# A change to a kernel

A Trainium2 kernel in raw Bass. Each change is traced through the code before it is run; then its result is given, and at the end why.

## The inputs

From the reference program:

~~~python
D_MODEL = 1024
BATCH = 1
SEQ = 256
DEPTH = 2
GRID_W = 64
N_Q_HEADS = 8
N_KV_HEADS = 2
HEAD_DIM = 64
Q_BLOCK = 128
ROPE_THETA = 10000.0
ATTN_WIDTH = N_Q_HEADS * HEAD_DIM
KV_WIDTH = N_KV_HEADS * HEAD_DIM
SGU_GROUPS = 8
SGU_WIDTH = 512
SGU_GROUP_DIM = SGU_WIDTH // SGU_GROUPS
SGU_CHUNK = 128
Q_END = ATTN_WIDTH
K_END = Q_END + KV_WIDTH
V_END = K_END + KV_WIDTH
Z_END = V_END + 2 * SGU_WIDTH
GA_END = Z_END + D_MODEL
IN_COLS = GA_END + D_MODEL
N_EXPERTS = 64
TOP_K = 8
N_GROUPS = 8
TOPK_GROUPS = 4
EXPERT_FF = 256
SHARED_FF = 256
ROUTED_SCALE = 2.5
MOE_BLOCK = 128
ALPHA = (2 * DEPTH) ** 0.25
BETA = (8 * DEPTH) ** -0.25
CTX_LEN = 256
N_MIXERS = 2
N_ATT = (DEPTH + 1) // 2
N_RWKV = DEPTH // 2
ATT_Q_HEADS = D_MODEL // HEAD_DIM
ATT_KV_HEADS = ATT_Q_HEADS // 4
ATT_GROUP = ATT_Q_HEADS // ATT_KV_HEADS
WINDOW = 128
BLOCK = 128
ROPE_BASE = 10000.0
RWKV_HEADS = D_MODEL // HEAD_DIM
DECAY_LORA = 64
ICLR_LORA = 64
GATE_LORA = 128
D_FF = 4 * D_MODEL
def setup_inputs(seed=0):
    out = dict(first_inputs(seed))
    for name, value in second_inputs(seed + 1).items():
        if name != "x":
            out[name + "_2"] = value
    return out
def setup_inputs(seed=0):
    import zlib
    import numpy as np
    out = dict(_drawn_inputs(seed))
    spreads = {}
    factors = {'q_scale': 8.0,
     'k_scale': 8.0,
     'sgu_ln_g': 8.0,
     'sgu_ln_b': 8.0,
     'b_spatial': 8.0,
     'w_branch_a': 2.785,
     'att_q_gain_2': 8.0,
     'att_k_gain_2': 8.0,
     'att_sink_2': 8.0,
     'rwkv_w1_2': 5.009,
     'rwkv_w2_2': 4.826,
     'rwkv_gn_g_2': 2.769,
     'rwkv_gn_b_2': 28.036}
    for name, (base, spread) in spreads.items():
        noise = np.random.default_rng([zlib.crc32(name.encode()), seed]).standard_normal(out[name].shape)
        drawn = base * np.exp(spread * noise) if base else spread * noise
        out[name] = jnp.asarray(drawn.astype(out[name].dtype))
    for name, factor in factors.items():
        out[name] = (out[name] * factor).astype(out[name].dtype)
    return out
~~~

## The kernel

This version passes the check below. Parts that the changes do not touch are left out, as marked.

~~~python
import math
from itertools import chain, groupby
from contextlib import ExitStack
import numpy as np
import concourse.bass as bass
from concourse import mybir
from concourse.alu_op_type import AluOpType as ALU
ACT = mybir.ActivationFunctionType
F32 = mybir.dt.float32
F32R = mybir.dt.float32r
AX = mybir.AxisListType.X
ALPHA = 4.0 ** 0.25
NRING = 5
# ... lines 14 to 34 left out
ARENA = 35144
EXPM05 = math.exp(-0.5)
class Values:
# ... lines 38 to 41 left out
    def last(self, *keys):
# ... lines 43 to 45 left out
        self.sem, self.at, self.n = sem, at, 0
# ... lines 47 to 57 left out
        self.tiles, self.of = tiles, {}
        self.restart()
    def restart(self):
        self.freed, self.turn, self.among = [() for _ in self.tiles], 0, range(8)
    def take(self, key, *freed):
        i = self.among[self.turn % len(self.among)]
        self.turn += 1
        return self.hold(i, key, *freed)
    def hold(self, i, key, *freed):
        old, self.freed[i], self.of[key] = self.freed[i], freed, self.tiles[i]
        return self.tiles[i], old
class Slots:
    def __init__(self, tiles, places, landed):
        self.places, self.tiles, self.landed, self.of, self.at = places, tiles, landed, {}, {}
        self.restart()
    def restart(self):
        self.used, self.turn, self.size = [() for _ in self.tiles], 0, NRING
    def take(self, key, used):
        i = self.turn % self.size
        self.turn = i + 1
        old, self.used[i], self.of[key], self.at[key] = self.used[i], used, self.tiles[i], self.places[i]
        return i, self.tiles[i], old
# ... lines 80 to 90 left out
        self.e, self.done = e, done
# ... lines 92 to 99 left out
class VectorSteps:
    def __init__(self, e, done):
        self.e, self.done = e, done
    def tt(self, out, a, b, op, key=None):
        self.e.wait_ge(*self.done.now())
        self.e.tensor_tensor(out, a, b, op).then_inc(*self.done(key))
    def stt(self, out, a, s, b, op0, op1, key=None):
        self.e.wait_ge(*self.done.now())
        self.e.scalar_tensor_tensor(out, a, s, b, op0, op1).then_inc(*self.done(key))
# ... lines 109 to 117 left out
    def rcp(self, out, a, key=None):
        self.e.wait_ge(*self.done.now())
        self.e.reciprocal(out, a).then_inc(*self.done(key))
# ... lines 121 to 138 left out
    def scan(self, out, a, b, key=None):
# ... lines 140 to 148 left out
    ins = None
    for i, (a, b) in enumerate(pairs):
        ins = pe.matmul(out, a, b, start=start and i == 0, stop=stop and i == len(pairs) - 1)
    return ins
def program(nc, D, out):
    ctx = ExitStack()
    with ctx:
        def sb(name, n):
            return ctx.enter_context(nc.sbuf_tensor(name, [128, n], F32))
        at = Values()
# ... lines 159 to 164 left out
        arena = sb("arena", ARENA + NRING * 2048)
# ... lines 166 to 181 left out
        flags = ctx.enter_context(nc.sbuf_tensor("flags", [128, 320], mybir.dt.int32))
        psum = Banks([ctx.enter_context(nc.psum_tensor(f"ps{i}", [128, 512], F32)) for i in range(8)])
        over_pe = signal("pe_over")
        over_act = signal("act_over")
        over_dve = signal("dve_over")
        over_landed = [signal(f"over_landed{l}") for l in range(2)]
        made = signal("pe_made")
        acted = signal("act_did")
        formed = signal("dve_did")
        filled = signal("pool_did")
# ... lines 192 to 198 stand in the diff
        VO = D["voff"]
        rw, rb, ltri, tri = (routing[:, i:j] for i, j in ((0, 512), (512, 576), (576, 640), (640, 832)))
        gate = [gates[:, 0:1024], gates[:, 1024:2048]]
        cr = condr[:, :].rearrange("p (k c) -> p k c", k=8)
        mv2 = mod2[:, :].rearrange("p (l v k s) -> p l v k s", l=2, v=6, k=8)
        XC = gates
        X = [XS[:, :].rearrange("p (k t) -> p k t", k=8), XC[:, :].rearrange("p (k t) -> p k t", k=8)]
        scanm = rw
        def vec(name, n=8):
            o = VO[name]
            return vecs[:, o:o + n]
        def keep_warm(pe, b, n):
            for _ in range(n):
                pe.matmul(b[:, 0:256], ident[:, :], condr[:, 0:256], start=True, stop=True)
        def carve(o, *sizes, end=ARENA):
            parts = []
            for n in sizes:
                parts.append(arena[:, o:o + n])
# ... lines 217 to 219 left out
        def load(sp, key, used, src, parts=None, also=()):
            i, tile, old = weights.take(key, [used, *also])
# ... lines 222 to 228 left out
        def freed(pe, old):
            for key in old:
                reach(pe, *at[key])
        def reach(pe, sem, n):
            if reached.get(sem, 0) < n:
                pe.wait_ge(sem, n)
                reached[sem] = n
        VECTORS = [(0, v) for v in range(6)] + [(1, v) for v in range(6)]
        FROM = (2, 8, 12)
        partial = [arena[:, ARENA - (NAHEAD + 1) * 2048 + i * 1024:ARENA - (NAHEAD + 1) * 2048 + i * 1024 + 1024] for i in range(2)]
# ... lines 239 to 247 left out
        def partial_dve(dve, do, n):
# ... lines 249 to 252 left out
            for k in (2 * q, 2 * q + 1):
# ... lines 254 to 256 left out
                else:
                    do.stt(a, src, cond[:, k:k + 1], a, ALU.mult, ALU.add, ("summed", n) if k % 2 else None)
        def sums_of_partial_pe(pe, u):
# ... lines 260 to 262 left out
            if v in (2, 5):
                for h in range(2):
                    b, old = psum.take(("mod sums", u, h), ("mod added", u, h))
                    freed(pe, old)
                    ins = pe.matmul(b[:, :], ones[:, :], a[:, h * 512:h * 512 + 512], start=True, stop=True)
            else:
                b, old = psum.take(("mod sums", u, 0), ("mod added", u, 0))
# ... lines 270 to 273 left out
        def mods_dve(dve, do, u):
            l, v = VECTORS[u]
            dve.wait_ge(*at["mod sums", u])
            if v in (2, 5):
                dve.wait_ge(*at["gate bias", l, v])
                for h in range(2):
                    dst = gate[v // 3][:, h * 512:h * 512 + 512]
                    do.tt(dst, psum.of["mod sums", u, h][:, :], dst, ALU.add, ("mod added", u, h))
            else:
                o = l * 32 + {0: 0, 1: 1, 3: 2, 4: 3}[v] * 8
                do.stt(mod1[:, o:o + 8], psum.of["mod sums", u, 0][:, 0:8], 1.0 if v in (1, 4) else 0.0,
                       vecs[:, VO[f"b_ada{l}"] + o - l * 32:VO[f"b_ada{l}"] + o - l * 32 + 8], ALU.add, ALU.add,
                       ("mod added", u, 0))
# ... lines 287 to 289 left out
        later = [[arena[:, 25120 + i * 2048 + c * 1024:26144 + i * 2048 + c * 1024] for c in range(2)] for i in range(2)]
# ... lines 291 to 299 left out
        def later_dve(dve, do, i):
            for m in range(len(LATER_AT)):
                if LATER_AT[m] == i:
# ... lines 303 to 306 left out
                    for k in (2 * q, 2 * q + 1):
                        src = piece[:, k % 2 * 1024:k % 2 * 1024 + 1024]
                        for c in range(2):
# ... lines 310 to 312 left out
                            else:
                                do.stt(a, src, f, a, ALU.mult, ALU.add, ("later summed", m) if k % 2 and c else None)
# ... lines 315 to 362 left out
        def mods(blk, l, *vs):
            return at.last(*[("mod", blk, l, v, 3) for v in vs])
# ... lines 365 to 389 left out
        def dve_pump(dve):
# ... lines 391 to 396 left out
            def closes(n, blk, l, v, q):
# ... lines 398 to 404 left out
                do.stt(mod2[:, o:o + 4].rearrange("p (c s) -> p c s", c=2), tmp, 0.0, bc(vecs[:, bo:bo + 2], 2, 2),
# ... lines 406 to 410 left out
        def turned_pe(pe, l, which, ready):
# ... lines 412 to 415 left out
            if l or which:
                keep_warm(pe, psum.of["turned", l, which, 0], 7 if which else 22)
# ... lines 418 to 474 left out
        class Heads:
# ... lines 476 to 487 left out
            def order(self):
                late, back = [], []
                def used(h, g):
# ... lines 491 to 673 left out
        def mixer_pool(pool, l):
# ... lines 675 to 677 left out
            pool.dma_start(rw, D["router_w"][l]).then_inc(*tables["router"](None, 16))
            pool.dma_start(rb, D["router_b"][l].partition_broadcast(128)).then_inc(*tables["router"](("router", l), 16))
            for dst, src in ((M.gain, D["qk_gain"][l].partition_broadcast(128)), (M.tabs, D["rope1"]),
# ... lines 681 to 684 left out
                pool.dma_start(dst, src).then_inc(*tables["mixer"](("mixer", l), 16) if dst is M.ws else tables["mixer"](None, 16))
        def gate_bias(pool, l, v):
            if l:
                ended(pool, ("mixer" if v == 2 else "moe", 0), "dve")
            pool.dma_start(gate[v // 3], D["b_gate"][l][(v // 3) * 1024:(v // 3) * 1024 + 1024].partition_broadcast(128)) \
                .then_inc(*tables[f"gate_bias_{v}"](("gate bias", l, v), 16))
# ... lines 691 to 965 left out
        def moe_pool(pool, l):
            ended(pool, ("mixer", l), "pe", "act", "dve")
            pool.dma_start(E.order, D["order"]).then_inc(*tables["order"](("order", l), 16))
            pool.dma_start(E.lg, D["ln2_g"][l].partition_broadcast(128)).then_inc(*tables["moe"](None, 16))
            pool.dma_start(E.lb, D["ln2_b"][l].partition_broadcast(128)).then_inc(*tables["moe"](("moe", l), 16))
# ... lines 971 to 995 left out
        def moe_pe(pe, l):
# ... lines 997 to 1079 left out
            for p, new, Q, ks in rounds(l):
                if new is not None:
                    ws = [[weights.of[name, l, e] for name in ("w_gate", "w_up")] for e in places_of(new)]
# ... lines 1083 to 1109 left out
                if new is not None:
# ... lines 1111 to 1116 left out
                    hidden(0, "w_gate").then_inc(*made(("gate", l, new)))
# ... lines 1118 to 1134 left out
                if new is not None:
                    hidden(1, "w_up").then_inc(*made(("up", l, new)))
# ... lines 1137 to 1183 left out
                def add(nh):
# ... lines 1185 to 1190 left out
                    ins.then_inc(*made(("added", l, p, nh)))
# ... lines 1192 to 1201 left out
        def moe_act(act, l):
# ... lines 1203 to 1212 left out
            act.wait_ge(*at["shared gate", l])
# ... lines 1214 to 1224 left out
            for p, new, Q, ks in rounds(l):
                if p >= 0:
                    act.wait_ge(*at["st out", l, p])
                    for nh in range(2):
                        act.wait_ge(*at["yd", l, p, nh])
                        if p:
                            act.wait_ge(*at["added", l, p - 1, nh])
                        do.act(E.YH[:, nh * 512:nh * 512 + 512], psum.of["yd", l, p, nh][:, :], ACT.Copy,
                               ("yh", l, p, nh), scale=E.ws[p % 2])
                if new is not None:
                    act.wait_ge(*at["up", l, new])
# ... lines 1236 to 1254 left out
        def moe_dve(dve, l):
# ... lines 1256 to 1266 left out
            both = E.HX[:, 512:768].rearrange("p (g r c) -> p g r c", g=16, r=2)
# ... lines 1268 to 1318 left out
            dve.wait_ge(*at["order", l])
# ... lines 1320 to 1348 left out
            for p, new, Q, ks in rounds(l):
# ... lines 1350 to 1377 left out
                if new == SHARE:
                    dve.wait_ge(*at["shared a", l])
                    dve.wait_ge(*at["shared up", l])
# ... lines 1381 to 1397 left out
            dve.wait_ge(*at["added", l, NR - 1, 0])
            gated(0, 0)
            dve.wait_ge(*at["added", l, NR - 1, 1])
# ... lines 1401 to 1442 left out
        def eighths_act(act, do, key, l, which, streams, m, added):
            for k in range(8):
                act.wait_ge(*at[*added, k])
# ... lines 1446 to 1611 left out
        def b_heads():
            return Heads("att", [1] * 16 + [2] * 16,
# ... lines 1614 to 1618 left out
                         lambda G: B.ov[:, G % 2 * 4:G % 2 * 4 + 4, B.first(8 * G) * 256:B.first(8 * G) * 256 + 256], B.mk, B.sk,
                         lambda h: 0 if h in OUT_AT else 1)
        def attention_pool(pool):
            ended(pool, ("moe", 1), "pe")
            pool.dma_start(B.gain, D["gain2"].partition_broadcast(128)).then_inc(*tables["attention"](None, 16))
            pool.dma_start(B.tabs, D["rope2"]).then_inc(*tables["attention"](None, 16))
            pool.dma_start(B.mask, D["mask"]).then_inc(*tables["attention"](None, 16))
            pool.dma_start(B.sk, D["sink"].partition_broadcast(128)).then_inc(*tables["attention"]("attention", 16))
# ... lines 1627 to 1643 left out
        def turning_pe(pe, s, src, warm=0):
            sv = src.rearrange("p (t n) -> p t n", t=2)
            for k2 in range(4):
                b, old = psum.take(("columns", s, k2), ("columns out", s, k2))
                freed(pe, old)
                if k2 == 0 and warm:
                    keep_warm(pe, b, warm)
# ... lines 1651 to 1657 left out
        def attention_pe(pe, pump):
# ... lines 1659 to 1688 left out
            keep_warm(pe, b, 6)
            for a in (6, 7):
                reach(pe, *at["qkT 2 out", a])
            def projected(mt, s, *done):
                w = weights.of["w_o", mt // 2].rearrange("p (k c) -> p k c", k=8)
                reach(pe, *at["w_o", mt // 2])
                b, old = psum.take(("attended", mt, s), ("attention added", mt, *done))
# ... lines 1696 to 1699 left out
            def context_out(h):
                if h in OUT_AT:
                    for G in range(2):
                        for i in range(2):
                            reach(pe, *at["att", "back out", G, i])
                    projected(h - OUT_AT[0], 1, "context")
            attend_pe(pe, pump, b_heads(), context_out)
            for G in range(4):
                for i in range(2):
                    reach(pe, *at["att", "back out", G, i])
# ... lines 1710 to 1739 left out
        def attention_dve(dve, pump):
# ... lines 1741 to 1761 left out
            for i, t in BLOCKS:
# ... lines 1763 to 1777 left out
                do.rcp(ss, ss)
# ... lines 1779 to 1785 left out
            def context_added(h):
                mt = h - OUT_AT[0] - 1
                if 0 <= mt < 8:
                    x = X[1][:, mt, :]
                    dve.wait_ge(*at["attended", mt, 1])
                    do.stt(x, psum.of["attended", mt, 1][:, 0:256], mv2[:, 0, 2, mt, 1:2], x, ALU.mult, ALU.add,
                           ("attention added", mt, "context"))
            attend_dve(dve, pump, b_heads(), context_added)
            for mt in range(8):
                dve.wait_ge(*at["attended", mt, 0])
                add_gated(do, 0, 0, mt, psum.of["attended", mt, 0], 1, ("attention added", mt))
            end("attention", "dve", formed)
        class ScanMemory:
            def __init__(self):
                r, k_, kk, b_, sg0, sg1, vT, z0, z1, self.cs, self.bo, self.kvec = carve(
                    0, *[2048] * 7, 512, 512, 1088, 128, 8)
                self.base = 7 * 2048 + 1024 + 1088 + 128 + 8
# ... lines 1803 to 1805 left out
                xg, xx, aT, mixa, mixb, mixc, kd, lo0, lo1, s0, s1, self.rows, self.R1 = carve(
                    self.base, *[2048] * 7, *[256] * 4, 512, 256)
                mixv, self.AB = carve(self.base + 18480 - 2048, 2048, 16)
                self.xx, self.aT, self.xg = v8(xx), v8(aT), v8(xg)
                self.mixed = v8(mixa), v8(mixb), v8(mixc), v8(mixv)
                self.sq = self.r, self.mixed[0]
                self.Rs = stage[:, 256:512], self.R1
                self.h, self.shift = X[1], (self.r, self.xx)
                self.low = lo0, lo1
                self.Y = self.sg
                self.kd = v8(kd)
                self.SG = s0, s1
                self.rec, self.mix0 = v8(tiles[3]), v8(tiles[4])
                self.G = [self.r, v8(tiles[4])]
# ... lines 1820 to 1825 stand in the diff
        class ScanBuffers:
            def __init__(self, d):
                (AR, BK, C, Ep, pc, GB, GK, GL0, GL1, Xn, Xt, Y, BN, KN, VN) = carve(
                    R.base + d * 9240, 1024, 1024, 512, 520, 16, 1024, 1024, *[512] * 8)
                self.AR, self.BK, self.GB, self.GK = (
                    a.rearrange("p (a e t) -> p a e t", a=8, e=2) for a in (AR, BK, GB, GK))
                self.GL = [v8(GL0), v8(GL1)]
                self.Xn, self.Xt, self.Y, self.C = (v8(a) for a in (Xn, Xt, Y, C))
                self.BKN, self.VU = [v8(BN), v8(KN)], [v8(VN), self.C]
                self.T, self.U1 = self.GL[0], self.Xn
# ... lines 1836 to 1843 left out
        def rwkv_pool(pool):
            ended(pool, ("mlp", 0), "pe", "act", "dve")
            pool.dma_start(R.cs, D["scan_c"]).then_inc(*tables["scan"](None, 16))
            pool.dma_start(R.bo, D["blockones"]).then_inc(*tables["scan"](None, 16))
            pool.dma_start(tri[:, 0:160], D["heads"]).then_inc(*tables["scan"]("scan", 16))
            pool.wait_ge(*at["scan"])
# ... lines 1850 to 1862 left out
        def features_sp(sp, s):
# ... lines 1864 to 1869 left out
            load(sp, ("a2", s), ("up a", s, 0, 3), D["a2"])
            load(sp, ("w1", s), ("low w", s), D["w1"])
            load(sp, ("w2", s), ("up w", s, 1, 3), D["w2"])
            if s == 0:
                for d in range(2):
                    load(sp, ("g1", d), ("gate low", d), D["g1"][d])
                    load(sp, ("g2", d), ("gate up", d, 3), D["g2"][d])
# ... lines 1877 to 1895 left out
        def features_pe(pe, s):
# ... lines 1897 to 1899 left out
            def lora(name, src, m, n, low, nd):
# ... lines 1901 to 1908 left out
                if name == "w":
                    b, old = psum.take(("up w", s, 0, 0), ("up w out", s, 0, 1))
                    freed(pe, old)
                    keep_warm(pe, b, 2)
                reach(pe, *at["low " + name + " out", s])
                for d in range(nd):
                    for q in range(4):
                        if (name, d, q) != ("w", 0, 0):
                            b, old = psum.take(("up " + name, s, d, q), ("up " + name + " out", s, d, 2 * q + 1))
# ... lines 1918 to 1922 left out
                        ins.then_inc(*made(("up " + name, s, d, q)))
# ... lines 1924 to 1927 left out
            reach(pe, *at["scan"])
# ... lines 1929 to 1934 left out
            for d in lora("w", R.mixed[2], 3, 128, R.low[0], 2):
                if d == 0:
                    spread_pe(pe, ("kk", s), R.rows, ("kk inverse", s), 0 if s else 7)
            if s == 0:
                for d in range(2):
                    w = weights.of["g1", d][:, 0:1024].rearrange("p (k c) -> p k c", k=8)
                    b, old = psum.take(("gate low", d), ("gate low out", d))
# ... lines 1942 to 1944 left out
                    group(pe, b[:, 0:256], [(w[:, k, :], R.xg[:, k, :]) for k in range(8)]).then_inc(*made(("gate low", d)))
                for d in range(2):
                    w = weights.of["g2", d]
                    reach(pe, *at["g2", d])
                    reach(pe, *at["gate low out", d])
                    for q in range(4):
                        b, old = psum.take(("gate up", d, q), ("gate up out", d, q))
# ... lines 1952 to 1956 left out
                        ins.then_inc(*made(("gate up", d, q)))
            end(("features", s), "pe", made)
        def head_sum(pe, b, k, src):
            j = 32 * (k % 4)
            return pe.matmul(b[j:j + 32, k // 4 * 256:k // 4 * 256 + 256], tri[:, 0:32], src[:, k, :], start=True, stop=True)
        def spread_pe(pe, key, rows, ready, warm=0):
            for j in range(4):
                _, old = psum.take((key, "spread", j), (key, "spread out", j))
                freed(pe, old)
            keep_warm(pe, psum.of[key, "spread", 0], warm)
            reach(pe, *at[ready])
            for h in range(2):
                for j in range(4):
                    ins = pe.matmul(psum.of[key, "spread", j][:, h * 256:h * 256 + 256], tri[32 * j:32 * j + 32, 32:160],
                                    rows[32 * j:32 * j + 32, h * 256:h * 256 + 256], start=True, stop=True)
                    if h:
                        ins.then_inc(*made((key, "spread", j)))
        def spread_dve(dve, do, key, dst, done=None):
            for j in range(4):
                dve.wait_ge(*at[key, "spread", j])
                do.tt(dst[:, j:8:4, :], dst[:, j:8:4, :], psum.of[key, "spread", j][:, :].rearrange("p (c t) -> p c t", c=2),
                      ALU.mult, (key, "spread out", j))
        def sums_pe(pe, key, src, ready):
            reach(pe, *at["scan"])
# ... lines 1981 to 1987 left out
        def features_act(act, s, before):
            do, key = ScalarSteps(act, acted), ("scan", s)
            if s == 1:
                eighths_act(act, do, key, 1, 0, [1], R, ("mlp added", 0, 1))
# ... lines 1992 to 1998 left out
            def lora(name, n, func, low, bias_of, outs):
                act.wait_ge(*at["low " + name, s])
                do.act(low[0:n, :], psum.of["low " + name, s][0:n, 0:256], func, ("low " + name + " out", s))
                for d, dst in enumerate(outs):
                    for q in range(4):
                        act.wait_ge(*at["up " + name, s, d, q])
                        for c in range(2):
                            mt = 2 * q + c
                            do.act(dst[:, mt, :], psum.of["up " + name, s, d, q][:, c * 256:c * 256 + 256], ACT.Sigmoid,
                                   ("up " + name + " out", s, d, mt), bias=bias_of(d)[:, mt:mt + 1])
            wide(1, R.k, range(4))
            lora("a", 64, ACT.Copy, R.low[1], lambda d: vec("a0"), [R.aT])
            act.wait_ge(*at["kk sums", s])
            do.act(R.rows, psum.of["kk sums", s][:, :], ACT.Sqrt, ("kk root", s))
            lora("w", 128, ACT.Tanh, R.low[0], lambda d: vec(f"w0_{d}"), R.sg)
            if s == 0:
                for d in range(2):
                    act.wait_ge(*at["gate low", d])
                    do.act(R.SG[d], psum.of["gate low", d][:, 0:256], ACT.Sigmoid, ("gate low out", d))
                for d in range(2):
                    for q in range(4):
                        act.wait_ge(*at["gate up", d, q])
                        do.cp(R.G[d][:, 2 * q:2 * q + 2, :], halves_of(("gate up", d, q)), ("gate up out", d, q))
# ... lines 2022 to 2030 left out
        def decays_dve(dve, s, d):
            do, sg = VectorSteps(dve, formed), R.sg[d].rearrange("p k t -> p (k t)")
            dve.wait_ge(*at["up w out", s, d, 7])
            for q in range(4):
                f = slice(q * 512, q * 512 + 512)
                do.scan(sg[:, f], scanm, sg[:, f])
                yield
        def shift_dve(do, s):
# ... lines 2039 to 2042 left out
            do.stt(xx, xx, 0.5, h, ALU.mult, ALU.subtract, ("shifted", s))
        def mix(do, s, m, dst):
            mu = vec(f"mu{m}")
            m = {0: 0, 1: 3, 2: 1, 3: 2, 4: 4, 5: 5}[m]
            for k in range(8):
                do.stt(dst[:, k, :], R.shift[s][:, k, :], mu[:, k:k + 1], R.h[:, k, :], ALU.mult, ALU.add, ("mix", s, m, k))
# ... lines 2049 to 2051 left out
        def context_dve(dve, do):
            do.ts(R.kvec, vec("k_a"), -1.0, 1.0, ALU.mult, ALU.add)
# ... lines 2054 to 2057 left out
            eighths_dve(dve, do, ("scan", 1), 1, 0, [1], R)
            dve.wait_ge(*at[("scan", 1), "normed", 1, 7])
            shift_dve(do, 1)
            mixtures(do, 1)
        def features_dve(dve, s, before):
            do, key = VectorSteps(dve, formed), ("scan", s)
# ... lines 2064 to 2081 left out
            for h in range(2):
                f = slice(4 * h, 4 * h + 4)
                dve.wait_ge(*at["up a out", s, 0, 4 * h + 3])
# ... lines 2085 to 2105 left out
        def steps(s, d):
            order = list(chunks(d))
# ... lines 2108 to 2121 left out
        def scan_pe(pe, s, d):
# ... lines 2123 to 2159 left out
            def read(y, G, away):
# ... lines 2161 to 2183 left out
            for j, c, z, _ in steps(s, d):
# ... lines 2185 to 2218 left out
                for lev in range(1, 5):
# ... lines 2220 to 2224 left out
                    if (s, d, j) == (0, 0, 3):
# ... lines 2226 to 2231 left out
                        ins.then_inc(*made(("bonus", lev - 1)))
# ... lines 2233 to 2260 left out
                last, = alternate(by_state(t))
                last.then_inc(*made(key("t")))
# ... lines 2263 to 2266 left out
                last, = alternate(heads(b, m.Xt, m.T, cross=True))
                last.then_inc(*made(key("u1")))
# ... lines 2269 to 2272 left out
                last, = alternate(heads(b, m.GL[1], m.U1, cross=True))
                last.then_inc(*made(key("w")))
                yield
                if s == 0:
                    y = two_banks("y")
                    last, = alternate(read(y, m.GK, False))
                    last.then_inc(*made(key("y values")))
                b = bank(key("u"), key("u out", 0), key("u out", 1))
                reach(pe, *at[key("w out")])
                last, = alternate(heads(b, m.Xt, m.T, cross=True))
                last.then_inc(*made(key("u")))
                if s == 0:
                    reach(pe, *at[key("y values")])
                    last, = alternate(read_state(y))
                    last.then_inc(*made(key("y state")))
# ... lines 2288 to 2292 left out
                last, = alternate(to_state(dz))
                last.then_inc(*made(key("dz")))
                if s == 0:
                    reach(pe, *at[key("y state")])
                    last, = alternate(read(y, m.GB, True))
                    last.then_inc(*made(key("y")))
                yield
        def scan_act(act, s, d):
# ... lines 2301 to 2308 left out
            def decays(j, c):
# ... lines 2310 to 2312 left out
                if d:
                    act.wait_ge(*at["from the end", s, d, c])
# ... lines 2315 to 2323 left out
            for j, c, _, after in steps(s, d):
# ... lines 2325 to 2335 left out
                for lev in range(1, 5):
# ... lines 2337 to 2341 left out
                    if lev == 4:
# ... lines 2343 to 2345 left out
                        for h, o in enumerate((slice(0, 64), slice(64, 128))):
# ... lines 2347 to 2364 left out
                if s == 0:
                    act.wait_ge(*at[key("y")])
                    for h in range(2):
                        do.cp(R.Y[d][:, 4 * h:4 * h + 4, c * 64:c * 64 + 64], half_of(key("y", h)), key("y out", h))
                    if (d, j) == (0, 3):
                        act.wait_ge(*at["bonus", "out", 3])
                        for k in range(8):
                            do.act(R.bonus[:, k, :], R.bonus[:, k, :], ACT.Identity, "bonus done" if k == 7 else None,
                                   bias=vec("gn_b")[:, k:k + 1])
                yield
        def scan_dve(dve, s, d):
# ... lines 2376 to 2378 left out
            def from_the_end(c):
                sums = R.sg[d][:, :, c * 64:c * 64 + 64]
                do.tt(m.Ep[:, :, 1:65], bc(sums[:, :, 63], 2, 64), sums, ALU.subtract)
                do.cp(m.Ep[:, :, 0], sums[:, :, 63], ("from the end", s, d, c))
            def scaled(j, c):
                t = slice(c * 64, c * 64 + 64)
# ... lines 2385 to 2387 left out
                do.stt(m.AR[:, :, 0, :], R.kk[:, :, t], -1.0, m.after, ALU.mult, ALU.mult, ("ar", s, d, c) if s else None)
                if s == 0:
                    do.tt(m.AR[:, :, 1, :], R.rec[:, :, t], m.until, ALU.mult, ("ar", s, d, c))
            dve.wait_ge(*at["scan"])
            if d == 0:
                do.ms(m.Ep[:, :, 0:1], 1.0)
            for j, c, z, after in steps(s, d):
# ... lines 2395 to 2423 left out
                for lev in range(1, 5):
                    dve.wait_ge(*at[key("ax", lev)])
                    do.tt(m.Y, bank(key("ax", lev)), bc(m.I, 1, 8), ALU.add, key("ax out", lev))
# ... lines 2427 to 2429 left out
                    if (s, d, j) == (0, 0, 3):
                        q = lev - 1
                        dve.wait_ge(*at["wide out", 0, 2, 3])
                        dve.wait_ge(*at["bonus", q])
                        do.tt(R.bonus[:, 2 * q:2 * q + 2, :], R.vT[:, 2 * q:2 * q + 2, :],
                              psum.of["bonus", q][:, :].rearrange("p (c t) -> p c t", c=2), ALU.mult, ("bonus", "out", q))
# ... lines 2436 to 2452 left out
        def scan_pool(pool, s, d):
            do, m = VectorSteps(pool, filled), SB[d]
            def grown(j, c):
                t = slice(c * 64, c * 64 + 64)
                if j:
                    pool.wait_ge(*at["bkn", s, d, chunks(d)[j - 1], 1])
                pool.wait_ge(*at["inverse", s, d, c])
                do.tt(m.BK[:, :, 0, :], R.b[:, :, t], m.C, ALU.mult, ("b", s, d, c))
                do.tt(m.BK[:, :, 1, :], R.k[:, :, t], m.C, ALU.mult, ("k", s, d, c))
            for j, c, z, after in steps(s, d):
# ... lines 2463 to 2473 left out
                for lev in range(1, 5):
# ... lines 2475 to 2479 left out
                    if (s, d, j) == (0, 0, 1):
                        pool.wait_ge(*at["gate low", 1])
                        do.tt(R.bonus[:, 2 * lev - 2:2 * lev, :], R.rec[:, 2 * lev - 2:2 * lev, :], R.k[:, 2 * lev - 2:2 * lev, :],
# ... lines 2483 to 2489 left out
        def with_ahead(scan, ahead):
            for _ in scan:
                next(ahead, None)
                yield
        def idle(n):
            for _ in range(n):
                yield
        AHEAD = ("scan", 0)
        def ahead_pe(pe):
            yield from idle(5)
            norm_pe(pe, AHEAD, 0, R.sq[0])
            yield from idle(28)
# ... lines 2502 to 2514 left out
        def ahead_act(act):
            do, ab = ScalarSteps(act, acted), R.AB[:, 0:8]
            for q in range(4):
                f = slice(2 * q, 2 * q + 2)
                do.act(R.sq[0][:, f, :], X[0][:, f, :], ACT.Square, (AHEAD, "squared", 0) if q == 3 else None)
                yield
            yield from idle(2)
            norm_root(act, do, AHEAD, 0, R.Rs[0])
            yield from idle(4)
# ... lines 2524 to 2527 left out
            yield from idle(21)
# ... lines 2529 to 2534 left out
        def ahead_dve(dve):
            do, ab = VectorSteps(dve, formed), R.AB[:, 0:8]
            h, xx = R.h, R.shift[0]
            yield from idle(7)
            do.stt(ab, mv2[:, 1, 1, :, 0], 1.0, vec("n1g1"), ALU.add, ALU.mult)
            dve.wait_ge(*at[AHEAD, "root", 0])
            for t in (slice(0, 128), slice(128, 256)):
                do.rcp(R.Rs[0][:, t], R.Rs[0][:, t])
                yield
            for q in range(4):
                f = slice(2 * q, 2 * q + 2)
# ... lines 2546 to 2549 left out
            yield from idle(2)
            for q in range(4):
                f = slice(2 * q, 2 * q + 2)
# ... lines 2553 to 2558 left out
            for q in range(4):
                f = slice(2 * q, 2 * q + 2)
                do.stt(xx[:, f, :], xx[:, f, :], 0.5, h[:, f, :], ALU.mult, ALU.subtract, ("shifted", 0) if q == 3 else None)
                yield
            for k in range(8):
                do.stt(R.mix0[:, k, :], xx[:, k, :], vec("mu0")[:, k:k + 1], h[:, k, :], ALU.mult, ALU.add, ("mix", 0, 0, k))
                yield
        def read_pe(pe, d):
            sums_pe(pe, ("mean", d), R.Y[d], ("y out", 0, d, chunks(d)[-1], 1))
            yield
            b, old = psum.take(("var sums", d), ("var root", d))
            freed(pe, old)
            for k in range(8):
                if k % 2 == 0:
                    reach(pe, *at["square", d, k // 2])
# ... lines 2574 to 2581 stand in the diff
                act.wait_ge(*at[("mean", d), "out", q])
                do.act(R.tq[d][:, 2 * q:2 * q + 2, :], R.Y[d][:, 2 * q:2 * q + 2, :], ACT.Square, ("square", d, q))
            yield
# ... lines 2585 to 2591 stand in the diff
                dve.wait_ge(*at[("mean", d), q])
                do.stt(Yd[:, 2 * q:2 * q + 2, :], psum.of[("mean", d), q][:, :].rearrange("p (c t) -> p c t", c=2), -1.0 / 64,
# ... lines 2594 to 2613 stand in the diff
        def rwkv_pe(pe):
            for s in (1, 0):
                features_pe(pe, s)
                in_turn(s, *(chain(scan_pe(pe, s, d), read_pe(pe, d)) if s == 0 else with_ahead(scan_pe(pe, s, d), ahead_pe(pe) if d == 0 else iter(()))
# ... lines 2618 to 2636 stand in the diff
            for s, before in ((1, ("mlp", 0)), (0, ("scan", 1))):
                features_act(act, s, before)
                ended(act, ("features", s), "pe", "dve")
                ways = [chain(scan_act(act, s, d), read_act(act, d)) if s == 0 else
                        with_ahead(scan_act(act, s, d), ahead_act(act) if d == 0 else iter(())) for d in range(2)]
                in_turn(s, *ways, between(values_act(act, s), ways[1], 5))
                end(("scan", s), "act", acted)
            end("read out", "act", acted)
        def rwkv_dve(dve):
            do = VectorSteps(dve, formed)
            for s, before in ((1, ("mlp", 0)), (0, ("scan", 1))):
                features_dve(dve, s, before)
                ended(dve, ("features", s), "pe", "act")
                ways = [chain(scan_dve(dve, s, d), read_dve(dve, d)) if s == 0 else
# ... lines 2651 to 2659 stand in the diff
            end("read out", "dve", formed)
        out_tmp = carve(0, 2048)[0].rearrange("p (t n) -> p t n", t=2)
        def last_pe(pe):
            reach(pe, *at["end", ("mlp", 1), "dve"])
            for k2 in range(4):
                b, old = psum.take(("rows", k2), ("rows out", k2))
                freed(pe, old)
                for t in range(2):
                    for kk in range(2):
                        k = 2 * k2 + kk
# ... lines 2670 to 2676 left out
        def sync(sp):
            sp.dma_start(vecs[:, :], D["vecs"]).then_inc(*tables["vecs"]("vecs", 16))
            sp.dma_start(cond[:, :], D["cond"]).then_inc(*tables["cond"]("cond", 16))
# ... lines 2680 to 2702 left out
        def scalar(act):
# ... lines 2704 to 2713 left out
            mlp_act(act, 1, 1, "read out")
# ... lines 2715 to 2717 left out
        def vector(dve):
# ... lines 2719 to 2737 left out
            mlp_dve(dve, pump, 1, 1, "read out")
# ... lines 2739 to 2743 left out
        def pool(gp):
            gp.memset(ident[:, :], 0.0).then_inc(*filled("zeros"))
            gp.wait_ge(*at["zeros"])
            gp.affine_select(out=ident[:, :], in_=ident[:, :], compare_op=ALU.not_equal, fill=1.0, base=0,
                             pattern=[[-1, 128]], channel_multiplier=1).then_inc(*filled("ident"))
            gp.dma_start(ltri, D["ltri"].partition_broadcast(128)).then_inc(*tables["ltri"]("ltri", 16))
            gp.dma_start(tri, D["tri"]).then_inc(*tables["tri"]("tri", 16))
            gp.dma_start(XS[:, :].rearrange("p (t n) -> p t n", t=2), D["x"].rearrange("(t p) n -> p t n", p=128)) \
                .then_inc(*tables["x"]("x", 16))
# ... lines 2753 to 2763 left out
        weights.fresh = None
        for engine in (sync, tensor, scalar, vector, pool):
            engine(rehearsal)
        at.counting = False
# ... lines 2768 to 2787 left out
def both(a, f):
    return np.stack([f(a[l]) for l in range(a.shape[0])])
def layout(I):
    I = {k: np.asarray(v) for k, v in I.items()}
    A = {}
# ... lines 2793 to 2818 left out
    put("gn_g", vs(I["rwkv_gn_g_2"][0]))
# ... lines 2820 to 2829 left out
    A["w_ada"] = both(I["w_ada"], ada_one)
    A["b_gate"] = np.stack([np.concatenate([I["b_ada"][l].reshape(6, 1024)[2], I["b_ada"][l].reshape(6, 1024)[5]]) for l in range(2)])
    A["w_in"] = both(I["w_in"], cols_i)
# ... lines 2833 to 2835 left out
    A["w_sp"] = both(I["w_spatial"], lambda w: np.ascontiguousarray(w.transpose(2, 0, 1)).reshape(128, 1024))
    A["w_ba"] = both(I["w_branch_a"], lambda w: cols_s(w, 512))
    A["w_bb"] = both(I["w_branch_b"], lambda w: cols_s(w, 512))
    A["w_out"] = both(I["w_out"], cols_s)
# ... lines 2840 to 2848 left out
    A["tri"] = np.concatenate([np.triu(np.ones((128, 128))), np.tile(np.arange(64.0), (128, 1))], 1).astype(np.float32)
    order = np.zeros((128, 353), np.float32)
    later = sorted(range(len(FIRST), 64), key=lambda e: (-CAPS[e], e))
    order[:, list(range(len(FIRST))) + later] = np.arange(64)
    bias = 63.0 - np.arange(64)
    bias[list(FIRST)] = 2.0 ** 20 * (len(FIRST) - np.arange(len(FIRST)))
    order[:, 64:128] = bias
    order[:, 128:192] = np.array(CAPS) + 0.5
    order[:, 192:320] = np.arange(128) + 1
    order[0:64, 320], order[0:64, 321:353] = bias, np.arange(64)[:, None]
    A["order"] = order
# ... lines 2860 to 2869 left out
def layout2(I):
    A = {}
# ... lines 2872 to 2879 left out
    A["mlp1"] = both(I["mlp_w1_2"], cols_s)
    A["mlp2"] = both(I["mlp_w2_2"], lambda w: np.ascontiguousarray(
        w.reshape(2, 16, 128, 8, 128).transpose(3, 0, 2, 1, 4)).reshape(8, 2, 128, 2048))
    A["w_rkv"] = both(I["rwkv_w_rkv_2"][0], cols_s)
# ... lines 2884 to 2888 left out
    A["g1"] = both(I["rwkv_g1_2"][0], lambda w: cols_s(w, 128)[0])
    A["g2"] = I["rwkv_g2_2"][0]
    A["rw_o"] = cols_s(I["rwkv_w_o_2"][0])
# ... lines 2892 to 2906 left out
    up, inc = (i[:, None] < i[None, :]).astype(np.float32), (i[:, None] <= i[None, :]).astype(np.float32)
# ... lines 2908 to 2922 left out
    D, given = {}, {}
    for name, a in arrays.items():
        D[name] = nc.dram_tensor("in_" + name, a.shape, F32, kind="ExternalInput").ap()
# ... lines 2926 to 2931 left out
~~~

## The check

Each version is built for the chip and then run in the instruction-level simulator with its race detector on. The run must end, and the outputs must be finite and agree with the reference within bounds. A version can fail by a data race, a semaphore race, a deadlock, NaN or inf, wrong values, a read of memory that it has not written, or a refusal by the build. The simulator fills memory that was never written with NaN and refuses most reads of bytes that still belong to an earlier tile. The race detector takes semaphore waits and drains, with what follows from them, as order. Queue order serves between TensorE's matmuls and transposes, except in the row-tile case below; on another engine it does not order a compute instruction's write after an earlier compute instruction's read, whatever the distance. It also counts as data races, when nothing orders them, two engines on one PSUM bank and 32-partition quadrant, reads included; two matmuls from different row tiles of one tiling mode into one bank and quadrant; and two Pool instructions in which different Q7 cores both read or both write the same 16 partitions, the cores being counted from each operand's start partition. A wait on an engine's compute instruction covers its earlier compute instructions. Most reads of SBUF or PSUM bytes last written under another tensor's name are refused, padding included.

## Change 1, to the kernel above

~~~diff
--- before.py
+++ after.py
@@ -192,7 +192,7 @@
         out_landed = signal("out_landed")
         tables = {name: signal("s_" + name) for name in
                   ("vecs", "cond", "ltri", "tri", "x", "router", "gate_bias_2", "gate_bias_5", "mixer", "moe", "attention",
-                   "scan", "order")}
+                   "scan", "order", "readout")}
         place = [ARENA + (NRING - 1 - i) * 2048 for i in range(NRING + NEXTRA)]
         tiles = [arena[:, o:o + 2048] for o in place]
         weights = Slots(tiles, place, [signal(f"landed{i}") for i in range(NRING + NEXTRA)])
@@ -1820,6 +1820,7 @@
                 self.tq, self.var = zip(*[carve(self.base + d * 9240, 2048, 512) for d in range(2)])
                 self.tq = [v8(a) for a in self.tq]
                 self.bonus = X[1]
+                self.last = arena[:, self.base + 3096:self.base + 5144]
             def dst_of(self, s, k):
                 return self.h[:, k, :]
         R = ScanMemory()
@@ -2574,8 +2575,19 @@
                 ins = head_sum(pe, b, k, R.tq[d])
             ins.then_inc(*made(("var sums", d)))
             yield
-            spread_pe(pe, ("var", d), R.var[d], ("var inverse", d), 8 * d)
-            yield
+            for h in range(2):
+                for j in range(4):
+                    b, old = psum.take(("var", d, h, j), ("var out", d, h, j))
+                    freed(pe, old)
+                if d and h == 0:
+                    keep_warm(pe, b, 8)
+                reach(pe, *at["var inverse", d, h])
+                for j in range(4):
+                    pe.matmul(psum.of["var", d, h, j][:, 0:256], tri[32 * j:32 * j + 32, 32:160],
+                              R.var[d][32 * j:32 * j + 32, h * 256:h * 256 + 256], start=True, stop=True) \
+                        .then_inc(*made(("var", d, h, j)))
+                yield
+                yield
         def read_act(act, d):
             do = ScalarSteps(act, acted)
             for q in range(4):
@@ -2585,7 +2597,7 @@
             act.wait_ge(*at["var sums", d])
             do.act(R.var[d], psum.of["var sums", d][:, :], ACT.Sqrt, ("var root", d), bias=epsg[:, 0:1], scale=1.0 / 64)
             yield
-            yield
+            yield from idle(4)
         def read_dve(dve, d):
             do, Yd = VectorSteps(dve, formed), R.Y[d]
             for q in range(4):
@@ -2594,20 +2606,31 @@
                        Yd[:, 2 * q:2 * q + 2, :], ALU.mult, ALU.add, (("mean", d), "out", q))
             yield
             dve.wait_ge(*at["var root", d])
-            do.rcp(R.var[d], R.var[d], ("var inverse", d))
-            yield
-            spread_dve(dve, do, ("var", d), Yd)
-            dve.wait_ge(*at["bonus done"])
-            for k in range(8):
-                do.stt(Yd[:, k, :], Yd[:, k, :], vec("gn_g")[:, k:k + 1], R.bonus[:, k, :], ALU.mult, ALU.add)
-            dve.wait_ge(*at["gate up out", d, 3])
-            do.tt(Yd, Yd, R.G[d], ALU.mult, ("gate used", d))
-            yield
+            for h in range(2):
+                f = slice(256 * h, 256 * h + 256)
+                do.rcp(R.var[d][:, f], R.var[d][:, f], ("var inverse", d, h))
+                yield
+                for q in (2 * h, 2 * h + 1):
+                    f = slice(2 * q, 2 * q + 2)
+                    for k in (2 * q, 2 * q + 1):
+                        dve.wait_ge(*at["var", d, h, k % 4])
+                        do.tt(Yd[:, k, :], Yd[:, k, :], psum.of["var", d, h, k % 4][:, 0:256], ALU.mult, ("var out", d, h, k % 4))
+                    dve.wait_ge(*at["bonus done"])
+                    for k in (2 * q, 2 * q + 1):
+                        do.stt(Yd[:, k, :], Yd[:, k, :], vec("gn_g")[:, k:k + 1], R.bonus[:, k, :], ALU.mult, ALU.add)
+                    dve.wait_ge(*at["gate up out", d, q])
+                    do.tt(Yd[:, f, :], Yd[:, f, :], R.G[d][:, f, :], ALU.mult, ("gate used", d) if q == 3 else None)
+                    if d:
+                        do.tt(R.Y[0][:, f, :], R.Y[0][:, f, :], Yd[:, f, :], ALU.add, ("both", q))
+                    if q % 2:
+                        yield
         def rwkv_sp(sp):
             features_sp(sp, 1)
             features_sp(sp, 0)
-            for i in range(4):
+            for i in range(3):
                 load(sp, ("rw_o", i), ("read out", 2 * i + 1), D["rw_o"][i])
+            sp.wait_ge(*at["gate used", 0])
+            sp.dma_start(R.last, D["rw_o"][3]).then_inc(*tables["readout"](("rw_o", 3), 16))
             weights.size = NRING
             for d in range(2):
                 weights.used[3 + d] = [("gate used", 1)]
@@ -2618,19 +2641,21 @@
                              for d in range(2)),
                         wide_pe(pe, s, 2, R.mixed[3]))
                 end(("scan", s), "pe", made)
-            for i in range(4):
-                w = weights.of["rw_o", i].rearrange("p (k c) -> p k c", k=8)
-                reach(pe, *at["rw_o", i])
-                for c in range(2):
-                    b, old = psum.take(("read out", 2 * i + c), ("read out added", 2 * i + c))
-                    freed(pe, old)
-                    if i == c == 0:
-                        keep_warm(pe, b, 10)
-                    for k in range(8):
-                        if i == c == 0 and k % 2 == 0:
-                            reach(pe, *at["both", k // 2])
-                        ins = pe.matmul(b[:, 0:256], w[:, k, c * 128:c * 128 + 128], R.Y[0][:, k, :], start=k == 0, stop=k == 7)
-                    ins.then_inc(*made(("read out", 2 * i + c)))
+            for mt in range(8):
+                b, old = psum.take(("read out", mt), ("read out added", mt))
+                freed(pe, old)
+            ws = [(R.last if i == 3 else weights.of["rw_o", i]).rearrange("p (k c) -> p k c", k=8) for i in range(4)]
+            for q in range(4):
+                reach(pe, *at["both", q])
+                for mt in range(8):
+                    i, c = mt // 2, mt % 2
+                    if q == c == 0:
+                        reach(pe, *at["rw_o", i])
+                    for k in (2 * q, 2 * q + 1):
+                        ins = pe.matmul(psum.of["read out", mt][:, 0:256], ws[i][:, k, c * 128:c * 128 + 128], R.Y[0][:, k, :],
+                                        start=k == 0, stop=k == 7)
+                    if q == 3:
+                        ins.then_inc(*made(("read out", mt)))
             end("read out", "pe", made)
         def rwkv_act(act):
             do = ScalarSteps(act, acted)
@@ -2651,9 +2676,6 @@
                         with_ahead(scan_dve(dve, s, d), ahead_dve(dve) if d == 0 else iter(())) for d in range(2)]
                 in_turn(s, *ways, chain(decays_dve(dve, s, 1), opening(ways[1], 3)))
                 end(("scan", s), "dve", formed)
-            for q in range(4):
-                f = slice(2 * q, 2 * q + 2)
-                do.tt(R.Y[0][:, f, :], R.Y[0][:, f, :], R.Y[1][:, f, :], ALU.add, ("both", q))
             for mt in range(8):
                 dve.wait_ge(*at["read out", mt])
                 add_gated(do, 1, 0, mt, psum.of["read out", mt], 1, ("read out added", mt))
~~~

### Trace

1. Hunks in order.
 - `tables` gains the semaphore "readout".
 - `ScanMemory` gains `R.last`, 2048 floats at `base + 3096`.
 - `read_pe` replaces `spread_pe` with two halves h of four [128,256] products, keys `("var", d, h, j)`, and more yields.
 - `read_act` idles 4 rounds.
 - `read_dve` inverts, scales and gates by halves, and adds Y[1] into Y[0] when d is 1.
 - `rwkv_sp` loads three rw_o tiles to ring slots and the fourth to `R.last`.
 - `rwkv_pe` takes eight banks and runs q outermost.
 - `rwkv_dve` drops its "both" loop.

2. Semaphore "readout". One DMA uses it: `.then_inc(*tables["readout"](("rw_o", 3), 16))`. PE waits through `reach(pe, *at["rw_o", i])`. The Trainium skill says a DMA's data has landed only at the full 16, and no second DMA shares this semaphore, so no other increment can meet the wait.

3. Bytes of `R.last`. `ScanBuffers(0)` starts at `R.base`: AR 0, BK 1024, C 2048, Ep 2560, pc 3080, GB 3096, GK 4120, GL0 5144. `R.last` is thus exactly GB and GK of d=0. `R.tq[0]` is 0..2048 and `R.var[0]` 2048..2560; the d=1 pair starts at 9240. No overlap with live read-out data.

4. Can the DMA overwrite GB or GK while PE still reads them? The last printed read is `read(y, m.GB, True)`, marked `key("y")`. Then ACT copies Y, PE forms the mean and "var sums", ACT makes "var root", DVE inverts, PE makes `("var", 0, 1, j)`, and DVE ends with `("gate used", 0)`. SP waits for that. A wait on a later PE instruction covers the earlier PE reads, and any producer of GB/GK had to be waited for by PE. Features data in the same floats (xx, aT) precede the scan by `ended(... ("features", s) ...)`.

5. Who writes those bytes after the DMA? The following MLP could, while PE reads `R.last` for mt 6 and 7. DVE issues all eight `add_gated` first, each after `at["read out", mt]`, so DVE is behind PE's last read. ACT's MLP body is left out; `mlp_act(act, 1, 1, "read out")` names the read-out. No printed line shows an early write.

6. Ring slots. Loads 0..2 carry used keys `("read out", 2i+1)`. The readers of tile i are mt = 2i and 2i+1, and the marker of mt = 2i+1 comes at q = 3 after both, so the slot is freed correctly. A fourth ring load might have waited on "read out" 1; it now goes elsewhere. Slots 3 and 4 still wait for `("gate used", 1)`, which is set at q = 3 after the last G[1] read.

7. Indices of the half products. `head_sum` puts head block k in rows 32*(k%4), columns k//4*256. Half h, row group j is therefore k = 4h + j. DVE at h=0 handles k = 0,1,2,3 and at h=1 k = 4..7, reading `psum.of["var", d, h, k % 4][:, 0:256]`. All match, and each of the four `("var out", d, h, j)` keys is set once.

8. Banks there. Each j has its own bank, so row tiles do not meet in one bank within a half. On reuse, `freed(pe, old)` waits for "var out" or the earlier release. For d=1 `keep_warm(pe, b, 8)` writes the j=3 bank with full-height matmuls, then a 32-row matmul at row 96 writes it. Are these different row tiles of one tiling mode? No: one uses the full array, the other a 32-row tile. The full-height one occupies those rows too, and PE issues it first.

9. `R.var` halves: DVE inverts columns 256:512 after PE has read 0:256 of the same tensor. Disjoint columns, each with its own `("var inverse", d, h)`.

10. Deadlock over rounds. PE steps: mean, var sums, h0, empty, h1, empty. DVE: mean, rcp0, products0, rcp1, products1. With a common start r, rcp0 at r+1 precedes PE h0 at r+2, products0 follows in r+2, rcp1 is r+3, PE h1 and products1 are r+4. ACT's root is r+1. Every dependency goes to the same or a later round, and every read-out bank is released in the round that takes it, so the two read-outs in a fixed order form no cycle.

11. Is Y[0] ready when d=1 adds? The old loop stood after both ways; now `if d:` adds inside way 1. It needs way 0's same half issued earlier on DVE. `in_turn` is left out; ways[0] is passed first, and the third DVE generator supplies way 1's decays before way 1 can use them, which points to way 1 running behind. Once issued later, `self.e.wait_ge(*self.done.now())` makes the add wait for prior DVE work.

12. Removed waits: "gate up out" d,3 becomes `d, q`, set by ACT for each q on exactly the two k blocks of f. "bonus done" is still awaited before each bonus read.

13. Read-out loop. Eight takes with eight banks hold eight open groups. The Trainium skill says `first_mm` clears a whole bank, and each group has its own bank, so start at k=0 cannot harm another. Trips: q=0 runs k=0,1 for mt 0..7; q=3 ends at k=7 and marks each mt. Should `among` be fewer than eight here, a later take would wait for an addition that needs q=3. `restart` sets `range(8)`; `in_turn`'s handling is left out and nothing printed narrows it.

14. PE reads Y[0] block q after `at["both", q]`; later DVE writes touch other k blocks. SP's wait for gate used 0 depends on no read-out matmul, so `rw_o` 3 arrives.

15. Weighing: no printed line gives a fault. The riskiest new access is the DMA into `R.last`, closed by `sp.wait_ge(*at["gate used", 0])`. Residual doubt lies in the unseen `in_turn` order, the bank set, and early MLP writes on ACT. The forecast is a pass.

Verdict before the run: it passes the check (chance of passing: 75 in 100).

### Result

The version passed the check.

## Why change 1 passed

A near version deadlocked:

~~~text
DeadlockException: Deadlock detected!
simulate(): machine quiescent with 5 timeline(s) still parked — deadlock:
  Core 0: PE waits for SP, SP waits for PE.
  The program has branches, so an instruction said to be still to come may never run.
  Core 0: PE is stuck at I-22542 (EventSemaphore, just before kernel.py:1962): s_scan (Sem121) is 48 and must be >= 64. SP I-6344 (DMACopy, kernel.py:2633) would add 16, but comes 26 instructions after I-6292, where SP is stuck.
[cut]
~~~

From that version to this one:

~~~diff
--- before.py
+++ after.py
@@ -193,5 +193,5 @@
         tables = {name: signal("s_" + name) for name in
                   ("vecs", "cond", "ltri", "tri", "x", "router", "gate_bias_2", "gate_bias_5", "mixer", "moe", "attention",
-                   "scan", "order")}
+                   "scan", "order", "readout")}
         place = [ARENA + (NRING - 1 - i) * 2048 for i in range(NRING + NEXTRA)]
         tiles = [arena[:, o:o + 2048] for o in place]
@@ -2631,5 +2631,5 @@
                 load(sp, ("rw_o", i), ("read out", 2 * i + 1), D["rw_o"][i])
             sp.wait_ge(*at["gate used", 0])
-            sp.dma_start(R.last, D["rw_o"][3]).then_inc(*tables["scan"](("rw_o", 3), 16))
+            sp.dma_start(R.last, D["rw_o"][3]).then_inc(*tables["readout"](("rw_o", 3), 16))
             weights.size = NRING
             for d in range(2):
~~~

The change could most easily have broken in the count of the semaphore for the late load of `R.last`. The code computes wait values by rehearsing `for engine in (sync, tensor, scalar, vector, pool)`, so SP's increments are numbered before Pool's.

The near version counted this load on `tables["scan"]`. SP's rehearsed load then took the first 16. Pool's three DMAs followed, so `tables["scan"]("scan", 16)` recorded 64 instead of 48. The body of `Values` is left out, but the message bears this out: s_scan "is 48 and must be >= 64", and SP's DMACopy "would add 16".

PE needs "scan" for its early head sums. SP can issue that DMA only after `sp.wait_ge(*at["gate used", 0])`, which depends on the scan. In the run SP was stuck even earlier, 26 instructions before the copy, on something PE had still to do. Hence "PE waits for SP, SP waits for PE".

With `"readout"` its own semaphore, "scan" is met by Pool's 48 and ("rw_o", 3) by its own 16. The rule comes from the code's counting and the message; the Trainium skill separately advises dedicating a semaphore to a DMA. A chip run of either version: not run.

The trace in hindsight. The forecast was right. Step 2 decided it: no second DMA uses "readout". It asked only whether a foreign increment could meet the wait, and did not work out that sharing "scan" would raise the value PE needs early, because sync is rehearsed before pool. Steps 4, 10 and 14 cover SP's wait and the rounds.



Steps 5, 10, 11 and 13 rested partly on left-out lines: the MLP bodies, `in_turn` and the bank set. The pass settles these for the simulator: no early write into `R.last` was caught, the moved add found Y[0] ready, and the eight takes did not lock.

To carry over. When a DMA from one engine is added in a kernel whose wait values are counted in a fixed rehearsal order, check which increments share its semaphore. A late increment that is counted first raises the value demanded of an early wait.
